# A change to a kernel

A Trainium2 kernel in raw Bass. Each change is traced through the code before it is run; then its result is given, and at the end why.

## The inputs

From the reference program:

~~~python
D_MODEL = 1024
BATCH = 1
SEQ = 512
DEPTH = 2
N_A = DEPTH // 2
N_B = DEPTH - N_A
HEAD_DIM = 64
MEM_LEN = 256
N_MEM_HEADS = 4
MEM_WIDTH = N_MEM_HEADS * HEAD_DIM
MIX_WIDTH = D_MODEL - MEM_WIDTH
CONV_CH = MIX_WIDTH
CONV_WIDTH = 31
N_FOX_HEADS = MIX_WIDTH // HEAD_DIM
D_FF = 2816
FFN_CONV_WIDTH = 3
BLOCK_Q = 128
RMS_EPS = 1e-6
LN_EPS = 1e-5
ROPE_THETA = 10000.0
N_SB_HEADS = D_MODEL // (2 * HEAD_DIM)
N_DSA_HEADS = D_MODEL // (2 * HEAD_DIM)
N_IDX_HEADS = 4
IDX_DIM = 64
DSA_TOPK_MAX = 256
N_DIFF_HEADS = D_MODEL // (2 * HEAD_DIM)
DIFF_DIM = HEAD_DIM
D_FF_2 = ((-(-8 * D_MODEL // 3)) + 255) // 256 * 256
SB_W = N_SB_HEADS * HEAD_DIM
DSA_W = N_DSA_HEADS * HEAD_DIM
EVEN_SPLITS = (SB_W, SB_W, SB_W, DSA_W, HEAD_DIM, HEAD_DIM, N_IDX_HEADS * IDX_DIM, IDX_DIM, N_IDX_HEADS)
EVEN_IN = sum(EVEN_SPLITS)
EVEN_OUT = SB_W + DSA_W
DIFF_W = N_DIFF_HEADS * 2 * DIFF_DIM
N_EVEN = (DEPTH + 1) // 2
N_ODD = DEPTH // 2
ALPHA = (2 * DEPTH) ** 0.25
def setup_inputs(seed=0):
    out = dict(first_inputs(seed))
    for name, value in second_inputs(seed + 1).items():
        if name != "x":
            out[name + "_2"] = value
    return out
def setup_inputs(seed=0):
    import zlib
    import numpy as np
    out = dict(_drawn_inputs(seed))
    spreads = {}
    factors = {'b_glu': 3.468,
     'ln_b': 3.742,
     'g_kv': 2.741,
     'g_mem': 8.0,
     'b_mod_2': 4.014,
     'lam_q1_2': 6.522,
     'lam_k1_2': 5.073,
     'lam_q2_2': 4.9,
     'lam_k2_2': 8.0,
     'subln_g_2': 22.841,
     'b_dw_f': 3.641}
    for name, (base, spread) in spreads.items():
        noise = np.random.default_rng([zlib.crc32(name.encode()), seed]).standard_normal(out[name].shape)
        drawn = base * np.exp(spread * noise) if base else spread * noise
        out[name] = jnp.asarray(drawn.astype(out[name].dtype))
    for name, factor in factors.items():
        out[name] = (out[name] * factor).astype(out[name].dtype)
    return out
~~~

## The kernel

This version passes the check below. Parts that the changes do not touch are left out, as marked.

~~~python
import itertools
import math
from contextlib import ExitStack
import concourse.bass as bass
from concourse import mybir
F32 = mybir.dt.float32
F32R = mybir.dt.float32r
B16 = mybir.dt.bfloat16
I32 = mybir.dt.int32
ACT = mybir.ActivationFunctionType
ALU = mybir.AluOpType
AX = mybir.AxisListType
P = 128
D = 1024
KD = D // P
# ... lines 16 to 18 left out
DH = 64
CONV = 768
NCONV = CONV // P
# ... lines 22 to 39 left out
SLOT = KD * STRIP
SLOTS = 3
DMA_SCRATCH = 2048
MOD_SLOTS = 2
MOD_STRIP = 1024
MOD_PARTS = 12
# ... lines 46 to 50 left out
def build(nc, a, out):
    ctx = ExitStack()
    with ctx:
# ... lines 54 to 56 left out
        raw = sb("raw", [P, 2, SLOT])
        wH = sb("wH", [P, SLOTS, SLOT], F32R)
# ... lines 59 to 65 left out
        before = sb("before", [P, P])
# ... lines 67 to 165 left out
            gate = sb("gate", [P, SEQ], F32, main)
# ... lines 167 to 200 left out
        def at(t, k, lo=0, hi=SEQ):
            return t[:, k, lo:hi] if isinstance(k, int) else t[:, bass.ds(k, 1), lo:hi].rearrange("p a n -> p (a n)")
        def span(t, lo, n):
            return t[:, :, lo:lo + n] if isinstance(lo, int) else t[:, :, bass.ds(lo, n)]
# ... lines 205 to 212 left out
                first = self.count
                self.count += n
                return first
        def sem(name):
            return ctx.enter_context(nc.semaphore(name))
# ... lines 218 to 224 stand in the diff
        mod_landed = [sem("mod_landed%d" % u) for u in range(MOD_SLOTS)]
        mod_free = [sem("mod_free%d" % u) for u in range(MOD_SLOTS)]
        out_written, affine_in = sem("out_written"), sem("affine_in")
        weights_high, weights_low = Signal("weights_high", "act"), Signal("weights_low", "dve")
        bank_read = [Signal("bank_read%d" % b, "pool") for b in range(RING)]
# ... lines 230 to 255 left out
        parts, lows = Signal("parts", "dve"), Signal("lows", "dve")
# ... lines 257 to 274 left out
                pass
        no_errands = NoErrands()
        class Strip:
            made = []
            landed = [0, 0]
            def __init__(self, form, kt, pieces, width, tokens, gain):
# ... lines 281 to 287 stand in the diff
                self.size = kt * width
# ... lines 289 to 296 stand in the diff
            def __init__(self, strip, f):
                self.strip, self.f = strip, f
                self.bank = next(Tile.ring)
                self.slot = len(Tile.made) % 4
                Tile.made.append(self)
                self.done = tile_done.reserve(1) + 1
                self.free = bank_read[self.bank].reserve(1)
                self.read = self.free + 1
            def groups(self):
                st = self.strip
                if st.form == "A":
                    def operands(wp, hp, k, lo=self.f * P):
                        return wp[:, st.part, k * st.width + lo:k * st.width + lo + P], hp[:, k, 0:st.tokens]
                    yield ps[:, self.bank, 0:st.tokens], operands
                else:
                    for j in range(2):
                        def operands(wp, hp, k, lo=(2 * self.f + j) * P):
                            return hp[:, k, lo:lo + P], wp[:, st.part, k * st.width:k * st.width + st.width]
                        yield ps[:, self.bank, j * st.width:j * st.width + st.width], operands
        def split_high(act, n):
            if n >= len(Strip.made):
                return
            st = Strip.made[n]
            act.wait_ge(raw_landed[st.slot], st.all_landed)
            if n >= SLOTS:
                act.wait_ge(tile_done.sem, Strip.made[n - SLOTS].tiles[-1].done)
            if st.gain is None:
                last = act.activation(wH[:, st.part, 0:st.size], raw[:, st.slot, 0:st.size], ACT.Copy)
            else:
                for k in range(st.kt):
# ... lines 327 to 343 stand in the diff
            st = Strip.made[n]
            dve.wait_ge(weights_high.sem, START + n + 1)
            if st.gain is None:
                last = dve.tensor_tensor(wL[:, st.part, 0:st.size], raw[:, st.slot, 0:st.size], wH[:, st.part, 0:st.size].bitcast(F32),
                                         ALU.subtract)
            else:
                for k in range(st.kt):
                    part = slice(k * st.width, k * st.width + st.width)
                    last = dve.scalar_tensor_tensor(wL[:, st.part, part], raw[:, st.slot, part], col(st.gain[0], st.gain[1] + k),
                                                    wH[:, st.part, part].bitcast(F32), ALU.mult, ALU.subtract)
            last.then_inc(weights_low.sem, 1)
        class Run:
            def __init__(self, form, count, kt, pieces, take, width=STRIP, tokens=SEQ, gain=None, order=None, lead=0):
                self.form, self.kt, self.take, self.lead = form, kt, take, lead
                self.strips = [Strip(form, kt, pieces(s), width, tokens, gain(s) if gain else None) for s in range(count)]
# ... lines 359 to 363 left out
            def tile_steps(self, pe, tile, srcH, srcL):
                n, last_group = tile.strip.n, None
                pe.wait_ge(bank_read[tile.bank].sem, tile.free)
                pe.wait_ge(weights_high.sem, START + n + 1)
                groups = list(tile.groups())
                for dst, operands in groups:
                    for t, (wp, hp) in enumerate(((wH, srcH), (wH, srcL), (wL, srcH))):
                        if t == 2:
                            pe.wait_ge(weights_low.sem, START + n + 1)
                        for k in range(self.kt):
                            left, right = operands(wp, hp, k)
                            last = pe.matmul(dst, left, right, start=(t == 0 and k == 0), stop=(t == 2 and k == self.kt - 1))
                        if t == 2 and dst is groups[-1][0]:
                            last.then_inc(tile_done.sem, 1)
                        yield
            def multiply_gated(self, pe, pair, srcH, srcL, gate):
                tiles = [t for st in pair for t in st.tiles]
                into = {t: next(t.groups()) for t in tiles}
                order = self.order or list(range(self.kt))
                together = self.kt - 2
                def high(tile, k):
                    dst, operands = into[tile]
                    pe.matmul(dst, *operands(wH, srcH, k), start=(k == order[0]), stop=False)
# ... lines 387 to 389 left out
                def low(tile, k):
                    dst, operands = into[tile]
                    return pe.matmul(dst, *operands(wH, srcL, k), start=False, stop=(k == order[-1]))
# ... lines 393 to 398 left out
                for some, i, new in rounds + [(tiles, i, True) for i in range(lead, together)]:
                    k = order[i]
                    if new:
                        gate.high(pe, k)
                    for tile in some:
# ... lines 404 to 416 stand in the diff
                    if i:
                        if new:
                            gate.low(pe, order[i - 1])
                        for tile in some:
                            low(tile, order[i - 1])
# ... lines 422 to 455 left out
        def columns(w, lo, n, k0=0, kt=KD):
            return span(w.rearrange("(k p) c -> p k c", p=P)[:, k0:k0 + kt, :], lo, n)
        def plain(w, lo=0, k0=0, kt=KD):
            return lambda s: [(0, STRIP, columns(w, s * STRIP + lo, STRIP, k0, kt))]
# ... lines 460 to 471 left out
        class Take:
# ... lines 473 to 477 left out
            def scalar(self, act):
                for s, st in self.numbered():
                    split_high(act, st.n + 2)
# ... lines 481 to 483 left out
            def vector(self, dve):
                for s, st in self.numbered():
                    split_low(dve, st.n + 2)
# ... lines 487 to 501 left out
        class TakeCopy(Take):
            def __init__(self, dst, scale=1.0):
                self.dst, self.scale = dst, scale
            def scalar_take(self, act, s, st):
                tile = st.tiles[0]
                act.wait_ge(tile_done.sem, tile.done)
                act.activation(self.dst[:, 2 * s, :], ps[:, tile.bank, :], ACT.Copy, scale=self.scale).then_inc(bank_read[tile.bank].sem, 1)
# ... lines 509 to 512 left out
        class TakeByScalar(Take):
            def __init__(self, dst, n=SEQ, first=0, scale=1.0):
                self.dst, self.n, self.first, self.scale = dst, n, first, scale
            def scalar_tile(self, act, tile):
                act.wait_ge(tile_done.sem, tile.done)
                act.activation(self.dst[:, self.first + tile.f, 0:self.n], ps[:, tile.bank, 0:self.n], ACT.Copy, scale=self.scale
# ... lines 519 to 526 left out
        class TakeValues(Take):
# ... lines 528 to 533 left out
            def scalar_tile(self, act, tile):
                if tile.f == 0:
                    to, values = self.halves(tile)
                    act.wait_ge(tile_done.sem, tile.done)
                    act.activation(to, values, ACT.Copy).then_inc(bank_read[tile.bank].sem, 1)
            def vector_tile(self, dve, tile):
                if tile.f == 1:
                    to, values = self.halves(tile)
                    dve.wait_ge(tile_done.sem, tile.done)
                    dve.tensor_copy(to, values).then_inc(bank_read[tile.bank].sem, 1)
        class TakeScaledValues(Take):
            def __init__(self, dst, root):
                self.dst, self.root = dst, root
            def scalar_tile(self, act, tile):
# ... lines 548 to 550 left out
                for j in range(2):
                    t = 2 * tile.f + j
                    last = act.activation(self.dst[:, t, s * w:s * w + w], ps[:, tile.bank, j * w:j * w + w], ACT.Copy,
                                          scale=rstd_col[:, t:t + 1])
                last.then_inc(bank_read[tile.bank].sem, 1)
        class TakeMemV(Take):
            def __init__(self, layer):
                self.layer = layer
            def scalar_tile(self, act, tile):
                act.wait_ge(tile_done.sem, tile.done)
                act.activation(memV[:, 2 * self.layer:2 * self.layer + 2, :], ps[:, tile.bank, 0:2 * MEM].rearrange("p (t c) -> p t c", t=2),
                               ACT.Copy).then_inc(bank_read[tile.bank].sem, 1)
        class TakeRope(Take):
# ... lines 564 to 580 left out
            def vector_tile(self, dve, tile):
                n, to = self.number(tile), self.dst(tile.strip.s, tile.f)
# ... lines 583 to 588 left out
                dve.tensor_tensor(to, to, tmpA[:, tile.slot, :], ALU.add).then_inc(rotated.sem, 1)
            def ready(self, pe, tile):
                pe.wait_ge(rotated.sem, self.turned0 + self.number(tile) + 1)
        class TakeSparse(TakeRope):
# ... lines 593 to 599 left out
            def scalar_tile(self, act, tile):
                if (tile.strip.s, tile.f) in self.ROPED:
                    super().scalar_tile(act, tile)
                else:
                    act.wait_ge(tile_done.sem, tile.done)
                    act.activation(angle[:, 0, :], ps[:, tile.bank, :], ACT.Copy).then_inc(bank_read[tile.bank].sem, 1)
# ... lines 606 to 609 left out
            def copy_keys(self, act):
# ... lines 611 to 614 left out
                act.activation(spK[DH:P, 0, :], spK[0:DH, 0, :], ACT.Copy).then_inc(sparse_keys.sem, 1)
            def keys_ready(self, pe):
                pe.wait_ge(sparse_keys.sem, self.keys0 + 1)
        class TakeResidual(Take):
# ... lines 619 to 628 left out
            def scalar_take(self, act, s, st):
# ... lines 630 to 635 left out
                for tile in st.tiles:
# ... lines 637 to 639 left out
                    act.activation(tmpA[:, tile.slot, :], x, ACT.Square).then_inc(squares.sem, 1)
# ... lines 641 to 687 left out
        class TakeLast(TakeResidual):
# ... lines 689 to 696 left out
            def scalar_take(self, act, s, st):
                if s == 1:
                    act.wait_ge(affine_in, 16 * 2 * QT)
                    act.activation(affine_high[:, :], affine_rows[:, :], ACT.Copy).then_inc(affine_split.sem, 1)
                if s == KD // 2 - 1:
                    fetch_root(act)
                for tile in st.tiles:
# ... lines 704 to 706 left out
                    act.activation(tmpA[:, tile.slot, :], x, ACT.Square).then_inc(squares.sem, 1)
                    if k < KD - 1:
                        act.activation(yT[:, k, :], x, ACT.Copy, scale=col(self.weight[0], self.weight[1] + k)).then_inc(weighted.sem, 1)
# ... lines 710 to 806 left out
        class TakeFF(Take):
# ... lines 808 to 821 left out
            def scalar(self, act):
# ... lines 823 to 825 left out
                for s in range(self.count + 1):
# ... lines 827 to 840 left out
                    if s:
                        act.wait_ge(ff_prod.sem, self.prod0 + s)
                        act.activation(gH[:, s - 1, :], ff_tmp[:, v, :], ACT.Copy).then_inc(ff_high.sem, 1)
# ... lines 844 to 880 left out
            def scalar_plain(self, act):
                for s, st in self.numbered():
# ... lines 883 to 887 left out
                    act.activation(gH[:, s, :], ff_tmp[:, s % 2, :], ACT.Copy).then_inc(ff_high.sem, 1)
# ... lines 889 to 914 left out
        def spread_quarters(pe, bank, src, row=0):
# ... lines 916 to 956 left out
        class NormParts(Parts):
# ... lines 958 to 995 left out
            def scalar(self, act):
                act.wait_ge(summed.sem, self.summed0 + 1)
                if self.bname:
                    act.activation(quarter_mean, ps[:, 6, 0:P], ACT.Copy).then_inc(means.sem, 1)
# ... lines 1000 to 1004 left out
                for k in range(KD):
                    act.wait_ge(parts.sem, self.part0 + k + 1)
# ... lines 1007 to 1028 left out
            def vector(self, dve):
# ... lines 1030 to 1051 left out
                for k in range(KD):
                    dve.scalar_tensor_tensor(xT[:, k, :], xT[:, k, :], col(self.gname, self.k0 + k), ps[:, 7, :],
                                             ALU.mult, ALU.mult).then_inc(parts.sem, 1)
# ... lines 1055 to 1154 left out
        class Mixed(Stage):
# ... lines 1156 to 1211 left out
            def logits(self, pe, t):
# ... lines 1213 to 1217 left out
                if not used:
                    for signal, count in self.first_use.get(bank, ()):
                        pe.wait_ge(signal.sem, count)
                if qt == 0:
                    pair.ready(pe)
                for hh in range(2):
                    lo = hh * DH
# ... lines 1225 to 1244 left out
            def value(self, pe, t):
# ... lines 1246 to 1249 left out
                if qt == 0:
                    used = [e for e in range(n) if self.outs[e] == self.outs[n]]
                    if not used:
                        for signal, count in self.first_use.get(self.outs[n], ()):
                            pe.wait_ge(signal.sem, count)
# ... lines 1255 to 1259 left out
                for k in range(blocks):
                    for hh in range(pair.heads):
                        lo, rows = (0, P) if pair.blend else (hh * DH, DH)
# ... lines 1263 to 1270 left out
            def tensor(self, pe):
                for signal, count in self.before:
                    pe.wait_ge(signal.sem, count)
                fill, units = self.filling(pe), len(self.units)
                for s in range(self.slots):
                    half = -(-self.steps[s] // 2)
                    logits_wait, turns_wait = self.busy.get(s, (0, 0))
                    if s in self.busy and self.norm:
                        signal, count = self.norm.free[1]
                        pe.wait_ge(signal.sem, count)
# ... lines 1281 to 1311 left out
            def scalar(self, act):
                units = len(self.units)
                for s in range(self.slots + 1):
# ... lines 1315 to 1320 left out
                    if s < units:
                        n, pair, qt = self.units[s]
                        seen, bank = self.seen(s), self.bank(s)
                        for hh in range(2):
                            c = self.mine(s) + hh
                            act.wait_ge(max_in.sem, self.max0 + 2 * s + hh + 1)
                            to = self.prob(s, hh)[:, 0:seen]
# ... lines 1328 to 1404 left out
            def take_scalar(self, act, n):
                act.wait_ge(value_in.sem, self.value0 + QT * n + QT)
                if self.norm is None:
                    act.activation(gH[:, self.pairs[n].out, :], self.out(n), ACT.Copy).then_inc(highs.sem, 1)
# ... lines 1409 to 1427 left out
        class HeadNorm:
# ... lines 1429 to 1443 left out
            def mean(self, pe, batch):
                if batch == 0:
                    for signal, count in self.free:
                        pe.wait_ge(signal.sem, count)
# ... lines 1448 to 1464 left out
            def take_scalar(self, act, n, product):
                act.activation(difQ[:, n, :], product, ACT.Copy).then_inc(heads_taken.sem, 1)
# ... lines 1467 to 1471 left out
            def high(self, act, n):
                act.wait_ge(normed.sem, self.normed0 + n + 1)
                act.activation(gH[:, n, :], difK[:, n, :], ACT.Copy).then_inc(highs.sem, 1)
# ... lines 1475 to 1530 left out
        class Tokens:
# ... lines 1532 to 1541 left out
            def scale(self, dve):
                for t, (src, to) in enumerate(self.tiles):
# ... lines 1544 to 1547 left out
                    dve.tensor_scalar(to, src, tok_inv[:, c:c + 1], None, ALU.mult).then_inc(normed.sem, 1)
        GAINS = 2 * KD
        class TokenGate:
# ... lines 1551 to 1572 left out
            def take_high(self, act, k):
                act.wait_ge(turned_heads.sem, self.turned0 + k + 1)
                act.activation(hH[:, k, :], ps[:, 6 + k % 2, :], ACT.Copy, scale=col("g_mix", k)).then_inc(highs.sem, 1)
            def take_low(self, dve, k):
                dve.wait_ge(highs.sem, self.high0 + k + 1)
                dve.scalar_tensor_tensor(hL[:, k, :], ps[:, 6 + k % 2, :], col("g_mix", k), hH[:, k, :].bitcast(F32), ALU.mult, ALU.subtract
                                         ).then_inc(lows.sem, 1)
        class RawTurn:
# ... lines 1581 to 1583 left out
            def steps(self, pe):
                for k in range(KD):
# ... lines 1586 to 1589 left out
                    yield
            def take(self, act, k):
                act.wait_ge(turned_heads.sem, self.turned0 + k + 1)
                act.activation(xT[:, k, :], ps[:, 6 + k % 2, :], ACT.Copy).then_inc(heads_taken.sem, 1)
        class MemTurn:
# ... lines 1595 to 1598 left out
            def steps(self, pe):
                pe.wait_ge(normed.sem, self.tokens.normed0 + 2)
                pe.wait_ge(heads_taken.sem, self.raw_turn.taken0 + KD)
                for i in range(KD // 2):
                    pe.wait_ge(lows.sem, self.low0 + i - 1)
                    for h in range(2):
                        for t, (src, to) in enumerate(self.tokens.tiles):
                            k = 2 * i + h
                            last = pe.transpose(ps[:, 6 + i % 2, (2 * h + t) * P:(2 * h + t) * P + P], to[:, k * P:k * P + P], ident[:, :])
                    last.then_inc(turned_heads.sem, 1)
                    yield
            def take_high(self, act, i):
                act.wait_ge(turned_heads.sem, self.turned0 + i + 1)
                for h in range(2):
                    last = act.activation(mH[:, 2 * i + h, :], ps[:, 6 + i % 2, h * MEM:h * MEM + MEM], ACT.Copy, scale=col("g_mem", 2 * i + h))
                last.then_inc(highs.sem, 1)
            def take_low(self, dve, i):
                dve.wait_ge(highs.sem, self.high0 + i + 1)
                for h in range(2):
                    k = 2 * i + h
                    last = dve.scalar_tensor_tensor(mL[:, k, :], ps[:, 6 + i % 2, h * MEM:h * MEM + MEM], col("g_mem", k),
                                                    mH[:, k, :].bitcast(F32), ALU.mult, ALU.subtract)
                last.then_inc(lows.sem, 1)
        class Modulation:
# ... lines 1623 to 1629 left out
            def load(self, pool, first, parts):
                for n in range(first * KD, (first + parts) * KD):
# ... lines 1632 to 1634 left out
                    layer, lo = p // (MOD_PARTS // 2), p % (MOD_PARTS // 2) * MOD_STRIP
                    pool.dma_start(mod_ring[:, u, :], a["w_mod_2"][layer][k * P:k * P + P, lo:lo + MOD_STRIP]).then_inc(mod_landed[u], 16)
# ... lines 1637 to 1657 left out
            def take_rows(self, act, p):
                act.wait_ge(mod_formed.sem, self.formed0 + 4 * p + 4)
                act.activation(mod_rows[:, :], ps[:, self.BANK, 0:self.GROUP_WIDTH], ACT.Copy).then_inc(mod_rowed.sem, 1)
# ... lines 1661 to 1665 left out
            def take_turned(self, act, p):
                act.wait_ge(mod_turned.sem, self.turned0 + p + 1)
                to = mod[:, KD * p:KD * p + KD].rearrange("p (g c) -> p c g", g=4)
                turned = ps[:, self.BANK, 0:self.GROUP_WIDTH].rearrange("p (c g q) -> p c g q", c=self.TURNS, q=GROUP)
                act.activation(to, turned[:, :, :, 0], ACT.Copy).then_inc(mod_taken.sem, 1)
# ... lines 1671 to 1678 left out
        class ModulationShare:
            UP, DOWN, SKIPPED = 2, 4, 2
            def __init__(self, modulation, first, parts):
                self.modulation, self.first, self.parts = modulation, first, parts
                self.adds, self.forms, self.turns, self.settles, self.biases = {}, {}, {}, {}, set()
            def plan(self, strips):
                p, k, nearest = self.first, 0, self.SKIPPED
                for i, st in enumerate(strips):
                    if i < nearest or p == self.first + self.parts:
# ... lines 1688 to 1695 left out
                assert p == self.first + self.parts
# ... lines 1697 to 1719 left out
        class Conv:
# ... lines 1721 to 1743 left out
            def make_diagonals(self, act, j, share):
                before = 2 * (j - self.BY_PE[0] - 1) + share + 1
                if before > 0:
                    act.wait_ge(taps_summed.sem, self.summed0 + before)
                for n in self.SHARES[share]:
                    last = act.activation(self.diagonal(n), ident[:, :], ACT.Copy, scale=self.weight(j, n))
# ... lines 1750 to 1756 stand in the diff
                    if i >= 2:
                        pe.wait_ge(conv_begun.sem, self.begun0 + j - 1)
                    for share, taps in enumerate(self.SHARES):
                        pe.wait_ge(diag_made.sem, self.made0 + 2 * i + share + 1)
                        for n in taps:
# ... lines 1762 to 1765 left out
                            if n % 2 or n == self.PE_TAPS - 1:
                                yield
            def begin(self, act, j, glu):
# ... lines 1769 to 1771 left out
                else:
                    act.wait_ge(glu_done.sem, glu.glu0 + j + 1)
                    act.activation(conv_y[:, j, :], conv_v[:, j, :], ACT.Identity, bias=col("b_dw_a", j), scale=self.weight(j, 0)
                                   ).then_inc(conv_begun.sem, 1)
            def rounds(self, dve):
                begun = 0
                for round in self.plan:
# ... lines 1779 to 1782 left out
                    for j, back in round:
                        to = conv_y[:, j, back:SEQ]
                        dve.scalar_tensor_tensor(to, conv_v[:, j, 0:SEQ - back], self.weight(j, back), to, ALU.mult, ALU.add)
# ... lines 1786 to 1790 left out
                    yield
        class ConvNorm(Parts):
            WIDTH = 1.0 / CONV
            SUMS = 6
            def __init__(self, conv):
# ... lines 1796 to 1798 left out
                self.root0, self.part0 = roots.reserve(1), parts.reserve(NCONV)
                self.mean0, self.spread0, self.inverted0 = means.reserve(1), spread_out.reserve(2), inverted.reserve(1)
                self.plain0 = plains.reserve(NCONV)
            def add_quarters(self, pe, lo, src, first, final):
                for g in range(QT):
                    last = pe.matmul(ps[GROUP * g:GROUP * g + GROUP, self.SUMS, lo:lo + P], ones[:, 0:GROUP], src[:, g * P:g * P + P],
                                     start=first and lo == 0, stop=final, skip_group_check=True)
# ... lines 1806 to 1825 left out
            def scalar_means(self, act):
                act.wait_ge(summed.sem, self.summed0 + NCONV)
                act.activation(quarter_square, ps[:, self.SUMS, 0:P], ACT.Square, scale=self.WIDTH).then_inc(squares.sem, 1)
                act.activation(quarter_mean, ps[:, self.SUMS, 0:P], ACT.Copy, scale=self.WIDTH).then_inc(means.sem, 1)
            def scalar(self, act):
                act.wait_ge(inverted.sem, self.inverted0 + 1)
                act.activation(quarter_inv, quarter_std, ACT.Sqrt).then_inc(roots.sem, 1)
                for k in range(NCONV):
                    act.wait_ge(parts.sem, self.part0 + k + 1)
# ... lines 1835 to 1852 left out
            def vector(self, dve):
# ... lines 1854 to 1858 left out
                for k in range(NCONV):
                    dve.scalar_tensor_tensor(conv_y[:, k, :], conv_y[:, k, :], col("ln_g", k), ps[:, 1, :], ALU.mult, ALU.mult
                                             ).then_inc(parts.sem, 1)
# ... lines 1862 to 1885 left out
        class Opening(Stage):
# ... lines 1887 to 1890 left out
            def __init__(self, glu, q_mem, mem):
                super().__init__()
                self.glu, self.q_mem, self.mem = glu, q_mem, mem
# ... lines 1894 to 1900 left out
            def gain_turned(self, pe):
                pe.wait_ge(gain_in, 16)
                pe.transpose(ps[:, 4, 0:GAINS], vec_rows[0:GAINS, 0, :], ident[0:GAINS, 0:GAINS]).then_inc(vectors_turned, 1)
            def columns_turned(self, pe):
                pe.wait_ge(columns_taken, 1)
                pe.wait_ge(first_vectors_in, 16 * (len(first_vector_loads) - 1))
                pe.wait_ge(vectors_in, 16 * len(vector_loads))
                for j in range(VT):
                    last = pe.transpose(ps[:, 4 + j // 4, j % 4 * P:j % 4 * P + P], vec_rows[:, j, :], ident[:, :])
# ... lines 1910 to 1915 stand in the diff
                pe.wait_ge(constants_in, 1)
                keep_busy(pe, 0, 11)
                self.gain_turned(pe)
                keep_busy(pe, 0, 6)
                self.gate.between = self.columns_turned
                self.glu.multiply_gated(pe, self.glu.strips[:1], hH, hL, self.gate)
                side = self.side(pe)
                pe.wait_ge(columns_taken, 2)
                for run, strips in ((self.glu, self.glu.strips[1:]), (self.q_mem, self.q_mem.strips)):
# ... lines 1925 to 1929 left out
                    for tile in run.strips[0].tiles:
                        for _ in run.tile_steps(pe, tile, mH, mL):
                            next(side, None)
            def scalar(self, act):
                fetch_root(act)
                self.x_tokens.statistics(act, tmpA[:, 0:2, :].rearrange("p a n -> p (a n)"))
# ... lines 1936 to 1950 stand in the diff
                act.drain().then_inc(columns_taken, 1)
                self.mem_tokens.statistics(act, tmpA[:, 2:4, :].rearrange("p a n -> p (a n)"))
                act.activation(silu_c[:, :], cols[:, row_of["c"]:row_of["c"] + KD], ACT.Silu)
                for s, st in enumerate(self.glu.strips):
                    split_high(act, st.n + 2)
                    self.glu.take.scalar_take(act, s, st)
# ... lines 1957 to 1962 left out
                    if s - 1 in self.conv.BY_PE:
                        self.conv.begin(act, s - 1, self.glu.take)
                    if s not in self.conv.BY_PE:
                        self.conv.begin(act, s, self.glu.take)
# ... lines 1967 to 1969 left out
                    if s == 1:
                        self.raw_turn.take(act, 6)
                        self.raw_turn.take(act, 7)
                        for i in range(KD // 2):
                            self.mem_turn.take_high(act, i)
                st = self.q_mem.strips[0]
                split_high(act, st.n + 2)
                self.q_mem.take.scalar_take(act, 0, st)
                for n, run in enumerate(self.mem):
                    st = run.strips[0]
                    split_high(act, st.n + 2)
                    if n == 0:
                        self.conv.begin(act, NCONV - 1, self.glu.take)
# ... lines 1983 to 1985 left out
                    next(self.rounds, None)
            def vector(self, dve):
                self.rounds = self.conv.rounds(dve)
                dve.wait_ge(constants_in, 1)
                dve.tensor_copy(ident16[:, :], ident[:, :])
# ... lines 1991 to 2006 stand in the diff
                    self.glu.take.vector_take(dve, s, st)
                    split_low(dve, st.n + 2)
                    if s == 1:
                        for i in range(KD // 2):
                            self.mem_turn.take_low(dve, i)
                            if i < KD // 2 - 1:
                                self.convolve(dve, self.ROUNDS["turn"])
                    self.convolve(dve, self.ROUNDS[s])
                split_low(dve, self.q_mem.strips[0].n + 2)
                self.convolve(dve, self.ROUNDS[6])
                for run, rounds in zip(self.mem, self.MEM_ROUNDS):
                    split_low(dve, run.strips[0].n + 2)
# ... lines 2019 to 2045 left out
        class Angles:
            def __init__(self):
                self.ready0, self.made0 = angles_in.reserve(1), tables_made.reserve(1)
            def turn_back(self, dve, n, quarter, part):
                to, turns = angle[:, n, :], angle[:, 3, :]
                if part == 0:
# ... lines 2052 to 2057 left out
                else:
                    dve.scalar_tensor_tensor(to, turns, -TWO_PI_HIGH, angle[:, 0, :], ALU.mult, ALU.add)
                    dve.drain()
                    dve.scalar_tensor_tensor(to, turns, -TWO_PI_LOW, to, ALU.mult, ALU.add)
                    dve.drain()
                    dve.tensor_scalar(to, to, quarter * 2.0 * math.pi, math.pi * (1 - 2.0 ** -22), ALU.add, ALU.min)
                    dve.drain()
                    dve.tensor_scalar(to, to, -math.pi * (1 - 2.0 ** -22), None, ALU.max)
# ... lines 2066 to 2098 left out
        class Choose:
# ... lines 2100 to 2109 left out
            def tensor(self, pe, st):
# ... lines 2111 to 2119 left out
                for n in self.scored_in.get(i, ()):
# ... lines 2121 to 2124 left out
                    lo, seen = h % 2 * DH, (qt + 1) * P
                    pe.matmul(ps[:, 6 + n % 2, 0:seen], ixQ[lo:lo + DH, h // 2, qt * P:qt * P + P], spK[lo:lo + DH, 1, 0:seen],
                              start=True, stop=True).then_inc(index_in.sem, 1)
            def scalar(self, act, st):
# ... lines 2129 to 2131 left out
                if i == 2:
                    act.wait_ge(values_turned.sem, self.turn0 + 1)
                    turned = ps[:, 7, :].rearrange("p (t c) -> p t c", t=QT)
                    act.activation(spV[:, :, 0:DH], turned[:, :, 0:DH], ACT.Copy)
                    act.activation(spV[:, :, DH:DH + IDX], turned[:, :, P - IDX:P], ACT.Copy, scale=IDX ** -0.5)
# ... lines 2137 to 2143 left out
            def vector(self, dve, st):
# ... lines 2145 to 2148 left out
                for n in self.scored_in.get(i, ()):
# ... lines 2150 to 2152 left out
                    weight, to = spV[:, qt, DH + h:DH + h + 1], chosen[:, qt, 0:seen]
                    if h == 0:
                        dve.tensor_scalar(to, angle[:, n % 4, 0:seen], weight, None, ALU.mult).then_inc(scored.sem, 1)
                    else:
                        dve.scalar_tensor_tensor(to, angle[:, n % 4, 0:seen], weight, to, ALU.mult, ALU.add).then_inc(scored.sem, 1)
# ... lines 2158 to 2183 left out
        class Stick(Stage):
# ... lines 2185 to 2203 left out
            def logits(self, pe, i):
# ... lines 2205 to 2207 left out
                for k, f in self.FIRST.items():
# ... lines 2209 to 2214 left out
                    for h in range(2):
                        lo = h * DH
# ... lines 2217 to 2237 left out
            def values(self, pe, i):
# ... lines 2239 to 2244 left out
                for k in range(QT):
# ... lines 2246 to 2248 left out
                    for h in range(2):
                        lo = i * P + h * DH
# ... lines 2251 to 2261 left out
            def take_high(self, act, i):
                act.wait_ge(stick_pv.sem, self.pv0 + i + 1)
                act.activation(gH[:, i, :], ps[:, self.bank(i), :], ACT.Copy).then_inc(highs.sem, 1)
            def scalar(self, act):
                fetch_table(act, ACT.Softplus)
                for i in range(self.PAIRS):
# ... lines 2268 to 2273 left out
                    for h in range(2):
                        for part, (lo, hi) in enumerate(((0, SEQ), (SEQ, 1280))):
                            act.wait_ge(stick_sum.sem, self.sum0 + 4 * i + 2 * h + part + 1)
                            act.activation(stick_w[:, h, lo:hi], self.z(h)[:, lo:hi], ACT.Exp).then_inc(stick_wt.sem, 1)
# ... lines 2278 to 2289 left out
            def take_low(self, dve, i):
                dve.wait_ge(highs.sem, self.gate.high0 + i + 1)
                dve.tensor_tensor(gL[:, i, :], ps[:, self.bank(i), :], gH[:, i, :].bitcast(F32), ALU.subtract).then_inc(lows.sem, 1)
# ... lines 2293 to 2302 left out
        class Output(Stage):
# ... lines 2304 to 2315 left out
            def load(self, pool, mixed):
# ... lines 2317 to 2319 left out
                for t in range(QT):
                    for lo, name in ((GROUP * t, "ln_ffn_g_2"), (GROUP * t + 3, "ln_ffn_b_2")):
                        pool.dma_start(affine_rows[lo:lo + 3, :], a[name][1].partition_broadcast(3)).then_inc(affine_in, 16)
# ... lines 2323 to 2335 left out
            def tensor(self, pe):
# ... lines 2337 to 2346 left out
                sum_quarters(pe, self.STATS, mean_of, tmpA[:, self.last_tile.slot, :], False, True).then_inc(summed.sem, 1)
# ... lines 2348 to 2364 left out
            def scalar(self, act):
                act.wait_ge(summed.sem, self.summed0 + 1)
                act.activation(quarter_square, ps[:, self.MEANS, 0:P], ACT.Square).then_inc(squares.sem, 1)
                act.activation(quarter_mean, ps[:, self.MEANS, 0:P], ACT.Copy, scale=row_marks[:, 0:1]).then_inc(means.sem, 1)
# ... lines 2369 to 2410 left out
        glu = Run("A", NCONV, KD, pairs_of(w, 0, w, CONV), TakeGlu())
# ... lines 2412 to 2565 left out
        def _(sp):
            for t in range(QT):
                sp.dma_start(tok_x[:, t, :], a["x"][0][t * P:t * P + P, :]).then_inc(x_in[t], 16)
            to, src = first_vector_loads[0]
            sp.dma_start(to, src).then_inc(gain_in, 16)
            loads[0].load(sp)
            for to, src in first_vector_loads[1:]:
                sp.dma_start(to, src).then_inc(first_vectors_in, 16)
            sp.wait_ge(raw_landed[0], loads[0].all_landed)
# ... lines 2575 to 2581 left out
        def _(pool):
# ... lines 2583 to 2604 left out
            for to, src in vector_loads:
                pool.dma_start(to, src).then_inc(vectors_in, 16)
# ... lines 2607 to 2669 left out
~~~

## The check

Each version is built for the chip and then run in the instruction-level simulator with its race detector on. The run must end, and the outputs must be finite and agree with the reference within bounds. A version can fail by a data race, a semaphore race, a deadlock, NaN or inf, wrong values, a read of memory that it has not written, or a refusal by the build. The simulator fills memory that was never written with NaN and refuses most reads of bytes that still belong to an earlier tile.

## Change 1, to the kernel above

~~~diff
--- before.py
+++ after.py
@@ -218,7 +218,7 @@
         tensor_done, scalar_done, vector_done = sem("tensor_done"), sem("scalar_done"), sem("vector_done")
         eps_in = sem("eps_in")
         constants_in, vectors_in, first_vectors_in, tables_in = sem("constants_in"), sem("vectors_in"), sem("first_vectors_in"), sem("tables_in")
-        gain_in, first_high, first_low = sem("gain_in"), sem("first_high"), sem("first_low")
+        gain_in, half_high, half_low = sem("gain_in"), sem("half_high"), sem("half_low")
         x_in, mem_in = [sem("x_in%d" % t) for t in range(QT)], [sem("mem_in%d" % t) for t in range(2)]
         vectors_turned, columns_taken = sem("vectors_turned"), sem("columns_taken")
         raw_landed = [sem("raw_landed0"), sem("raw_landed1")]
@@ -281,7 +281,8 @@
                 self.n, self.slot, self.part = len(Strip.made), len(Strip.made) % 2, len(Strip.made) % SLOTS
                 Strip.made.append(self)
                 self.form, self.kt, self.pieces, self.width, self.tokens, self.gain = form, kt, pieces, width, tokens, gain
-                Strip.landed[self.slot] += 16 * len(pieces)
+                self.shares = 1 if self.n else 2
+                Strip.landed[self.slot] += 16 * len(pieces) * self.shares
                 self.all_landed = Strip.landed[self.slot]
                 wide = -(-tokens // (2 * P)) if form == "B" else -(-width // P)
                 self.tiles = [Tile(self, f) for f in range(wide)]
@@ -289,8 +290,10 @@
             def load(self, queue):
                 to = raw[:, self.slot, 0:self.size].rearrange("p (k c) -> p k c", k=self.kt)
                 queue.wait_ge(weights_low.sem, START + self.n - 1)
-                for lo, hi, src in self.pieces:
-                    queue.dma_start(to[:, :, lo:hi], src).then_inc(raw_landed[self.slot], 16)
+                some = self.kt // self.shares
+                for k in range(0, self.kt, some):
+                    for lo, hi, src in self.pieces:
+                        queue.dma_start(to[:, k:k + some, lo:hi], src[:, k:k + some, :]).then_inc(raw_landed[self.slot], 16)
         class Tile:
             made = []
             ring = itertools.cycle(range(RING))
@@ -327,17 +330,18 @@
                     part = slice(k * st.width, k * st.width + st.width)
                     last = act.activation(wH[:, st.part, part], raw[:, st.slot, part], ACT.Copy, scale=col(st.gain[0], st.gain[1] + k))
             last.then_inc(weights_high.sem, 1)
-        def split_high_part(act, st, part, signal):
+        def split_high_part(act, st, part):
             half = slice(part * st.size // 2, (part + 1) * st.size // 2)
-            act.wait_ge(raw_landed[st.slot], st.all_landed)
-            act.activation(wH[:, st.part, half], raw[:, st.slot, half], ACT.Copy).then_inc(signal, 1)
-        def split_low_part(dve, st, part, signal):
+            act.wait_ge(raw_landed[st.slot], st.all_landed // 2 if part < st.shares - 1 else st.all_landed)
+            act.activation(wH[:, st.part, half], raw[:, st.slot, half], ACT.Copy).then_inc(weights_high.sem if part else half_high, 1)
+        def split_low_part(dve, st, part):
             half = slice(part * st.size // 2, (part + 1) * st.size // 2)
-            dve.wait_ge(first_high, 1)
             if part:
                 dve.wait_ge(weights_high.sem, START + st.n + 1)
+            else:
+                dve.wait_ge(half_high, st.n + 1)
             dve.tensor_tensor(wL[:, st.part, half], raw[:, st.slot, half], wH[:, st.part, half].bitcast(F32), ALU.subtract
-                              ).then_inc(signal, 1)
+                              ).then_inc(weights_low.sem if part else half_low, 1)
         def split_low(dve, n):
             if n >= len(Strip.made):
                 return
@@ -404,13 +408,13 @@
                         if i == 0:
                             pe.wait_ge(bank_read[tile.bank].sem, tile.free)
                         if i == 0 and tile.strip.n == 0:
-                            pe.wait_ge(first_high, 1)
+                            pe.wait_ge(half_high, 1)
                         if i == (0 if tile.strip.n else self.kt // 2):
                             pe.wait_ge(weights_high.sem, START + tile.strip.n + 1)
                         high(tile, k)
                     for tile in some:
                         if i == 0 and tile.strip.n == 0:
-                            pe.wait_ge(first_low, 1)
+                            pe.wait_ge(half_low, 1)
                         if i == (0 if tile.strip.n else self.kt // 2):
                             pe.wait_ge(weights_low.sem, START + tile.strip.n + 1)
                         weight_low(tile, k)
@@ -1750,7 +1754,6 @@
                 last.then_inc(diag_made.sem, 1)
             def taps(self, pe, mem_turn, glu):
                 yield
-                yield
                 pe.wait_ge(lows.sem, mem_turn.low0 + KD // 2)
                 for i, j in enumerate(self.BY_PE):
                     pe.wait_ge(glu_done.sem, glu.glu0 + j + 1)
@@ -1910,6 +1913,7 @@
                 last.then_inc(vectors_turned, 1)
             def side(self, pe):
                 yield from self.raw_turn.steps(pe)
+                yield
                 yield from self.mem_turn.steps(pe)
                 yield from self.conv.taps(pe, self.mem_turn, self.glu.take)
             def tensor(self, pe):
@@ -1936,15 +1940,14 @@
                 act.wait_ge(vectors_turned, 1)
                 act.activation(cols[:, 0:GAINS], ps[:, 4, 0:GAINS], ACT.Copy)
                 act.drain().then_inc(columns_taken, 1)
-                split_high_part(act, self.glu.strips[0], 0, first_high)
+                split_high_part(act, self.glu.strips[0], 0)
                 self.gate.take_high(act, 0)
                 self.gate.take_high(act, 1)
-                split_high_part(act, self.glu.strips[0], 1, weights_high.sem)
-                self.gate.take_high(act, 2)
-                self.gate.take_high(act, 3)
-                split_high(act, 1)
-                for k in range(4, KD):
+                split_high_part(act, self.glu.strips[0], 1)
+                for k in range(2, KD):
                     self.gate.take_high(act, k)
+                    if k in (4, 5):
+                        split_high_part(act, self.glu.strips[1], k - 4)
                 act.wait_ge(vectors_turned, 2)
                 act.activation(cols[:, GAINS:4 * P], ps[:, 4, GAINS:4 * P], ACT.Copy)
                 act.activation(cols[:, 4 * P:VT * P], ps[:, 5, 0:(VT - 4) * P], ACT.Copy)
@@ -1991,16 +1994,15 @@
                 dve.tensor_copy(causal16[:, :], causal[:, :])
                 dve.tensor_copy(before16[:, :], before[:, :])
                 self.x_tokens.scale(dve)
-                split_low_part(dve, self.glu.strips[0], 0, first_low)
+                split_low_part(dve, self.glu.strips[0], 0)
                 dve.wait_ge(columns_taken, 1)
                 self.gate.take_low(dve, 0)
                 self.gate.take_low(dve, 1)
-                split_low_part(dve, self.glu.strips[0], 1, weights_low.sem)
-                self.gate.take_low(dve, 2)
-                self.gate.take_low(dve, 3)
-                split_low(dve, 1)
-                for k in range(4, KD):
+                split_low_part(dve, self.glu.strips[0], 1)
+                for k in range(2, KD):
                     self.gate.take_low(dve, k)
+                    if k in (4, 5):
+                        split_low_part(dve, self.glu.strips[1], k - 4)
                 self.mem_tokens.scale(dve)
                 dve.wait_ge(columns_taken, 2)
                 for s, st in enumerate(self.glu.strips):
~~~

### Trace

1. Hunks in order.
- `first_high`/`first_low` become `half_high`/`half_low`; the semaphore count stays equal.
- `Strip.__init__` adds `shares` (1 for strip 0, else 2) and multiplies the `raw_landed` target by it.
- `Strip.load` issues each piece as `shares` DMAs over k, all on `raw_landed[slot]`.
- `split_high_part`/`split_low_part` lose the `signal` argument and wait on half of `all_landed` for an early part. They touch `raw`, `wH`, `wL`, `weights_high`, `weights_low`.
- `multiply_gated` renames two waits.
- `taps` loses one `yield`; `side` gains one between `raw_turn` and `mem_turn` (banks 6, 7).
- `Opening.scalar` and `Opening.vector` split strip 1 in two parts, after gate columns 4 and 5 instead of whole after column 3.

2. Names. `half_high` is incremented by ACT for part 0 of strip 0 (value 1) and of strip 1 (value 2); `half_low` likewise by DVE. PE waits for 1 on each, and value 1 can only come from strip 0, because one in-order engine makes both increments. DVE waits `half_high, st.n + 1`: 1 for strip 0, 2 for strip 1. No printed line still uses an old name.

3. Is the removed `dve.wait_ge(first_high, 1)` missed in part 1? Part 1 now waits only for `weights_high.sem, START + st.n + 1`. ACT increments that after part 1, which stands behind part 0 in a strict FIFO, and DVE has already waited for part 0. Nothing is lost there.

4. Counts of `weights_high` and `weights_low`. Strip 0 part 1 gives START+1 and strip 1 part 1 gives START+2. The later `split_high(act, st.n + 2)` starts at n=2 and gives START+3. Each strip still contributes exactly one to each signal. PE reads strip 1's `wH` only after `weights_high` reaches START+2 and its `wL` only after `weights_low` does, both issued behind the part-0 halves.

5. Targets in `load`. Strip 0: shares 1, `some = 8`, one round over the pieces. Strip 1: shares 2, `some = 4`, k = 0 and 4. If `pairs_of` yields two pieces, as its name and the `glu` call suggest, there are four DMAs of 16, making 64 on `raw_landed[1]`, and `all_landed = 64`. The target is right for the full strip. With even `kt` this holds for later strips also. An odd `kt` would issue three rounds against a factor of two, for instance kt=7 with k = 0, 3, 6. The `kt` of the feed-forward strips is left out, so nothing is concluded.

6. Reuse of a slot. Strip n loads after `weights_low.sem, START + n - 1`, which is the low part of strip n-2, the last reader of that slot. For strip 1 the wait is START+0, which is met at once. Strip 3 needs START+2, which DVE posts after both halves of strip 1. So loads two strips apart never share the semaphore in flight, and whole-strip waits at `all_landed` are exact.

7. Now the half wait: `act.wait_ge(raw_landed[st.slot], st.all_landed // 2 if part < st.shares - 1 else st.all_landed)`. For strip 0, `0 < 0` is false, so both parts wait for the whole strip. For strip 1, part 0 gives `0 < 1`, so ACT waits for 32 of 64, and part 1 waits for 64. Part 0 then reads `raw[:, 1, 0:size//2]`, which is k = 0..3, written by the first two of the four DMAs.

8. Does reaching 32 mean the first two DMAs landed? The loop in `load` has a single `queue.wait_ge` before it and none between `k = 0` and `k = 4`. All four DMAs are therefore issued back to back and are in flight together on one semaphore. The Trainium skill's DMA page, on why a DMA increments by 16, states that each participating engine posts its own +1. When two DMAs in flight share one semaphore, a wait for the earlier multiple can pass through the later DMA's early completions, and stale partitions were observed.

9. In numbers: engines 0..14 may each have finished all four of their shares, 60 counts, while engine 15 has finished none. The wait for 32 has passed with engine 15's partitions of k = 0..3 still unwritten. The same page says completion is not FIFO per issuing engine. Different increments can thus meet the wait for 32.

10. Does another line order the second share behind the first? The visible SP text waits `raw_landed[0]` for strip 0 before the remaining loads, which concerns slot 0 only. Lines 2575 to 2581 are left out, but inside `Strip.load` no wait can be placed by the caller between the shares. On ACT, `take_high(4)` before the half read waits on PE's gate, which says nothing of these DMAs. `half_high` reaching 2 only follows the ACT read. The wait stays ambiguous.

11. Consequences on `wH`/`wL`. DVE's part-0 subtract is behind the same unsafe wait through `half_high`, so both halves of the split can read bytes still being written. On a timing in which the first shares land first, the values would be right.

12. The moved `yield`. The number of steps before `taps` is unchanged: 8 raw, 1, 4 mem, 1. If STRIP holds two tiles per strip and three steps a tile, strip 1 runs raw 0..5, strip 2 runs raw 6, 7, the empty step and mem 0..2, and strip 3's first step runs mem 3. ACT at `s == 1` waits for mem 3 through `take_high(act, 3)`. Can PE reach it? It needs strip 3's `weights_high`, posted by `split_high(act, st.n + 2)` earlier in that same `s == 1` trip. The side step comes after t = 0, before `weights_low` is wanted, and DVE posts that too before `take_low`. The bank of strip 3's first tile depends on RING, which is left out. With four banks it was freed by a tile of strip 1, and strip 1's take stands before the mem takes. No cycle shows for RING = 4.

13. The moved strip 1 split. ACT takes column 4, splits part 0, takes column 5, splits part 1; DVE follows the same order. PE in `multiply_gated` over `strips[:1]` waits only on strip 0. A late DMA stalls this chain without closing a loop, since strip 1's load depends only on START+0 and strip 0's landing.

14. Weighing. The fault first met is the wait for 32 on `raw_landed[1]` with four DMAs of 16 outstanding. It is present in the program on every schedule, though wrong data appears only on some, and it occurs early in `Opening.scalar`. The race detector is expected to report it as a semaphore race rather than as wrong values. A data race on `raw` is the same fault under another name. The unseen odd `kt` ranks below.

Verdict before the run: it fails with a semaphore race (chance of passing: 12 in 100).

### Result

The version failed with a semaphore race.

~~~text
SemaphoreRace: Activation (I-14456) waits for semaphore $119 raw_landed0 >= 32, which can be met by SP (I-58) (incremented it to 16), SP (I-59) (incremented it to 32) and also by SP (I-60) (incremented it to 48), SP (I-61) (incremented it to 64): on hardware the wait may pass after either.
~~~

## Trying a fix

The message names `raw_landed0`, with four increments of 16 by SP and a wait of Activation for 32. The trace's mechanism fits, but not its strip: `self.shares = 1 if self.n else 2` gives 2 shares to strip 0, where `self.n` is 0, and 1 to every other. `load` therefore issues strip 0 as four DMAs, k = 0 to 3 first, with no wait between, so `all_landed` is 64. The changed wait in `split_high_part` takes `st.all_landed // 2`, 32, for part 0. DMAs are not ordered across engines, so the shares for k = 4 to 7 can help fill that count. The first share needs a semaphore of its own, which keeps its early split. A wait between the shares would instead hold back the second load. The part waits of strip 1 already ask for its whole count.

~~~diff
--- before.py
+++ after.py
@@ -220,4 +220,5 @@
         constants_in, vectors_in, first_vectors_in, tables_in = sem("constants_in"), sem("vectors_in"), sem("first_vectors_in"), sem("tables_in")
         gain_in, half_high, half_low = sem("gain_in"), sem("half_high"), sem("half_low")
+        half_landed = sem("half_landed")
         x_in, mem_in = [sem("x_in%d" % t) for t in range(QT)], [sem("mem_in%d" % t) for t in range(2)]
         vectors_turned, columns_taken = sem("vectors_turned"), sem("columns_taken")
@@ -283,5 +284,5 @@
                 self.form, self.kt, self.pieces, self.width, self.tokens, self.gain = form, kt, pieces, width, tokens, gain
                 self.shares = 1 if self.n else 2
-                Strip.landed[self.slot] += 16 * len(pieces) * self.shares
+                Strip.landed[self.slot] += 16 * len(pieces)
                 self.all_landed = Strip.landed[self.slot]
                 wide = -(-tokens // (2 * P)) if form == "B" else -(-width // P)
@@ -293,6 +294,7 @@
                 some = self.kt // self.shares
                 for k in range(0, self.kt, some):
+                    landed = raw_landed[self.slot] if k + some == self.kt else half_landed
                     for lo, hi, src in self.pieces:
-                        queue.dma_start(to[:, k:k + some, lo:hi], src[:, k:k + some, :]).then_inc(raw_landed[self.slot], 16)
+                        queue.dma_start(to[:, k:k + some, lo:hi], src[:, k:k + some, :]).then_inc(landed, 16)
         class Tile:
             made = []
@@ -333,5 +335,8 @@
         def split_high_part(act, st, part):
             half = slice(part * st.size // 2, (part + 1) * st.size // 2)
-            act.wait_ge(raw_landed[st.slot], st.all_landed // 2 if part < st.shares - 1 else st.all_landed)
+            if part < st.shares - 1:
+                act.wait_ge(half_landed, 16 * len(st.pieces))
+            else:
+                act.wait_ge(raw_landed[st.slot], st.all_landed)
             act.activation(wH[:, st.part, half], raw[:, st.slot, half], ACT.Copy).then_inc(weights_high.sem if part else half_high, 1)
         def split_low_part(dve, st, part):
~~~

`half_landed` receives exactly 32, all from the two DMAs that part 0 reads. `raw_landed[0]` receives 32 from the second share, and later strips add one share each, so both waits are exact. Part 1 stands behind part 0 on ACT, so `weights_high` still covers the whole strip. SP's wait on `raw_landed[0]` now counts only the second share's increments; strip 2 still waits for `weights_low`. One semaphore more and a fault in the moved `yield` remain smaller risks. Chance of passing: 86 in 100.

The patched version passed the check.

The run confirms that the wait for 32 on `raw_landed[0]` was the fault, and no deadlock or wrong value showed behind it; the patched version was not run on a chip. The patch cures the fault: each share of strip 0 has its own full count, and the early split of its first half stays. What it gives up is that `raw_landed[0]` alone no longer counts all the DMAs of strip 0. No other printed place needs mending.

## Why change 1 failed

A wait on a semaphore that DMAs raise shows that the data of the DMAs it counts has landed only at their full count, and only if no other DMA in flight can help to meet that count. The rule stands in the message and in the Trainium skill's DMA page. Before the change each printed wait on `raw_landed` was for `all_landed`, the slot's whole count up to and including that strip, so the order in which the DMAs of one load finished did not matter. By the DMA page, the wait for 32 can pass on a chip while part of k = 0 to 3 is still unwritten; this was not run.

The trace in hindsight. Right mechanism, wrong strip: the trace inverted the conditional and placed the fault on strip 1. Steps 8 and 9 decided the kind. False: step 1, "1 for strip 0, else 2" (2 for strip 0, else 1), and that `split_low_part` also waits on half of `all_landed` (only `split_high_part` does; DVE waits on `half_high`); step 5, "Strip 0: shares 1, `some = 8`" (2 and 4), "Strip 1: shares 2, `some = 4`" (1 and 8) and "making 64 on `raw_landed[1]`" (32 there, 64 on `raw_landed[0]`); step 7, "For strip 0, `0 < 0` is false" (`0 < 1`, true) and "For strip 1, part 0 gives `0 < 1`" (`0 < 0`); step 14, "the wait for 32 on `raw_landed[1]`". Steps 8 to 11 carry the wrong strip. The odd-`kt` doubt of step 5 is moot, as only strip 0 is split. Step 12 rested on guesses about STRIP and RING; the patched version keeps that `yield` move and passed, so no deadlock there.

To carry over. When one load is split into several DMAs so that a reader can start early, check that the early wait is for the full count of the first share, and that no increment of a later share can help to meet it: the later share has another semaphore, or is ordered after that wait or after the first share's increments. Evaluate the conditional that picks which load is split.
